# A change to a kernel

A Trainium2 kernel in raw Bass for eight cores. Each change is traced through the code before it is run; then its result is given, and at the end why.

## The inputs

From the reference program:

~~~python
D_MODEL = 2048
BATCH = 4
SEQ = 2048
DEPTH = 1
CHUNK = 64
HGRN_WIDTH = D_MODEL // 2
HGRN_HEAD_DIM = 128
HGRN_HEADS = HGRN_WIDTH // HGRN_HEAD_DIM
GMLP_WIDTH = D_MODEL // 2
GMLP_CHUNK = 128
GMLP_HEADS = 8
GMLP_HEAD_DIM = GMLP_WIDTH // GMLP_HEADS
D_FF = 4 * D_MODEL
PLE_DIM = 256
EPS = 1e-6
kernel_name = "hybrid_hgrn2_gmlp_gated_block"
def setup_inputs(seed: int = 0) -> dict:
    key = jax.random.key(seed)
    ks = jax.random.split(key, 24)
    f32 = jnp.float32
    n_in = 4 * HGRN_WIDTH + 2 * GMLP_WIDTH + 2 * D_MODEL
    def nrm(k, shape, fan_in):
        return jax.random.normal(k, shape, f32) * (fan_in ** -0.5)
    def gain(k, shape):
        return 1.0 + 0.02 * jax.random.normal(k, shape, f32)
    return {
        "x": jax.random.normal(ks[0], (BATCH, SEQ, D_MODEL), f32),
        "p": jax.random.normal(ks[1], (DEPTH, BATCH, SEQ, PLE_DIM), f32),
        "norm_mix": gain(ks[2], (DEPTH, D_MODEL)),
        "w_in": nrm(ks[3], (DEPTH, D_MODEL, n_in), D_MODEL),
        "lb_logits": 0.1 * jax.random.normal(ks[4], (DEPTH + 1, HGRN_WIDTH), f32),
        "hgrn_norm": gain(ks[5], (DEPTH, HGRN_HEAD_DIM)),
        "w_a_out": nrm(ks[6], (DEPTH, HGRN_WIDTH, D_MODEL), HGRN_WIDTH),
        "gmlp_ln_g": gain(ks[7], (DEPTH, GMLP_WIDTH)),
        "gmlp_ln_b": 0.02 * jax.random.normal(ks[8], (DEPTH, GMLP_WIDTH), f32),
        "w_spatial": nrm(ks[9], (DEPTH, GMLP_HEADS, GMLP_CHUNK, GMLP_CHUNK), GMLP_CHUNK),
        "b_spatial": gain(ks[10], (DEPTH, GMLP_HEADS, GMLP_CHUNK)),
        "w_b_out": nrm(ks[11], (DEPTH, GMLP_WIDTH, D_MODEL), GMLP_WIDTH),
        "w_o": nrm(ks[12], (DEPTH, D_MODEL, D_MODEL), D_MODEL),
        "norm_ffn": gain(ks[13], (DEPTH, D_MODEL)),
        "w_ff1": nrm(ks[14], (DEPTH, D_MODEL, D_FF), D_MODEL),
        "w_ff2": nrm(ks[15], (DEPTH, D_FF, D_MODEL), D_FF),
        "norm_ple": gain(ks[16], (DEPTH, D_MODEL)),
        "w_ple_gate": nrm(ks[17], (DEPTH, D_MODEL, D_MODEL), D_MODEL),
        "w_ple_proj": nrm(ks[18], (DEPTH, PLE_DIM, D_MODEL), PLE_DIM),
        "norm_final": gain(ks[19], (D_MODEL,)),
    }
~~~

## The kernel

This version passes the check below. Parts that the changes do not touch are left out, as marked.

~~~python
from contextlib import ExitStack
import numpy as np
import concourse.bass as bass
import concourse.mybir as mybir
from concourse.bass_utils import run_bass_kernel_spmd
F32 = mybir.dt.float32
BF16 = mybir.dt.bfloat16
AF = mybir.ActivationFunctionType
ALU = mybir.AluOpType
D = 2048
T = 1024
NH = 8
EPS = 1e-6
NSLOT = 4
BLK = 4096
C_GMIX, C_GFFN, C_GPLE, C_GFIN, C_L0, C_L1, C_HN, C_LNG, C_LNB, C_ID, C_MASK, NCV = 0, 16, 32, 48, 64, 72, 80, 81, 89, 97, 225, 353
def weight_blocks():
    blks = []
    for k in range(2):
        blks.append(("w_in", k * 1024, 1024, [(4096, 512)]))
    for j in range(2, 4):
        blks.append(("w_in", 0, D, [(4096 + j * 256, 256)]))
    for a in range(2):
        for k in range(2):
            blks.append(("w_in", k * 1024, 1024, [(2048 + a * 512, 512)]))
    for h in range(NH):
        blks.append(("w_in", 0, D, [(1024 + h * 128, 128), (h * 128, 128)]))
        blks.append(("w_in", 0, D, [(3072 + h * 128, 128)]))
    for a in range(2):
        for k in range(2):
            blks.append(("w_in", k * 1024, 1024, [(5120 + a * 512, 512)]))
    for n in range(16):
        blks.append(("w_in", 0, D, [(6144 + n * 128, 128), (8192 + n * 128, 128)]))
        blks.append(("w_ab", 0, 1024, [(n * 128, 128)]))
    for j in range(8):
        blks.append(("w_o", 0, D, [(j * 256, 256)]))
    for q in range(4):
        for j in range(8):
            blks.append(("w_ff1", 0, D, [(q * 2048 + j * 256, 256)]))
        for j in range(8):
            blks.append(("w_ff2", q * 2048, D, [(j * 256, 256)]))
    blks.append(("w_ple_proj", 0, 256, [(0, 2048)]))
    for j in range(8):
        blks.append(("w_ple_gate", 0, D, [(j * 256, 256)]))
    return blks
NBLK = 4 + 4 + 16 + 4 + 32 + 8 + 64 + 1 + 8
# ... lines 47 to 63 left out
LOADS = load_order()
LOAD_AT = {what: i for i, (what, blk, n) in enumerate(LOADS)}
def pack_weights(ws):
    blks = weight_blocks()
    out = np.zeros((len(blks), 128, BLK), np.float32)
    for i, (name, r0, K, cols) in enumerate(blks):
# ... lines 70 to 77 left out
        W = ws[name]
# ... lines 79 to 82 left out
class Signal:
    def __init__(self, nc, marks, name, step=1):
        self.sem = nc.alloc_semaphore(name=name)
        self.step, self.value = step, 0
        self.marks = marks.setdefault(name, {})
    def on(self, *event):
        self.value += self.step
        self.marks[event] = self.value
        return self.sem, self.step
    def also(self, *event):
        self.marks[event] = self.value
    def after(self, *event):
        return self.sem, self.marks.get(event, 1)
def mixer_order():
    out = [("V", 1, i) for i in range(8)] + [("V", 0, i) for i in range(8)] + [("V", 2, i) for i in range(8)]
    values = [(i + j, a) for i in (0, 4) for a in range(2) for j in range(4)]
    for X in range(10):
        a, b = X - 2, X - 1
        for k in range(8):
            if 0 <= a < NH:
                out += [[("attn", a, 0), ("spre", a)], [("attn", a, 1), ("kv", a, 0)],
                        [("kv", a, 1), ("intra", a, 0), ("intra", a, 1)], [("inter", a, 0), ("inter", a, 1), ("sqo", a)],
                        [("on", a)], [], [], []][k]
            if k == 4:
                if 0 <= b < NH:
                    out.append(("ek", b))
                if 0 <= a < NH:
                    out.append(("oln", a))
                if 0 <= b < NH:
                    out.append(("decay", b))
                if 0 <= a < NH:
                    out.append(("onorm", a))
                if X < NH:
                    out.append(("logf", X))
            if 0 <= b < NH:
                out += [[], [], [], [], [], [], [("tk", b)], [("tkp", b)]][k]
            if X < NH:
                out.append([("fp", X, 0), ("fp", X, 1), ("f", X, 0), ("f", X, 1), ("q", X, 0), ("q", X, 1), ("g", X, 0),
                            ("g", X, 1)][k])
                if X == 5 and k < 7:
                    out += [("V", 3, k)] if k < 6 else [("V", 3, 6), ("V", 3, 7)]
            else:
                g = 8 * (X - 8) + k
                out.append(("v", *values[g]))
                if g == 1:
                    out.append(("wmask", 0))
                if g in (2, 3):
                    out.append(("bt", g - 2))
                if g >= 2 and values[g - 2][1]:
                    out.append(("vn", values[g - 2][0]))
                if g and values[g - 1][1]:
                    out.append(("vst", values[g - 1][0]))
                out += [("sp", h, 0) for h in {10: (0,), 12: (1, 2), 13: (3, 4), 14: (5, 6), 15: (7,)}.get(g, ())]
    out += [("vn", 6), ("vst", 7)]
    out.append(("vn", 7))
    return out
def emit(marks):
    nc = bass.Bass("TRN2", target_bir_lowering=False)
    xT_d = nc.dram_tensor("xT", [D, T], F32, kind="ExternalInput").ap()
    xpT_d = nc.dram_tensor("xpT", [D, T], F32, kind="ExternalInput").ap()
    pT_d = nc.dram_tensor("pT", [256, T], F32, kind="ExternalInput").ap()
    wb_d = nc.dram_tensor("wb", [NBLK, 128, BLK], F32, kind="ExternalInput").ap()
    cv_d = nc.dram_tensor("cvec", [128, NCV], F32, kind="ExternalInput").ap()
    bsp_d = nc.dram_tensor("bsprow", [1, 1024], F32, kind="ExternalInput").ap()
    wsp_d = nc.dram_tensor("wspT", [128, 1024], F32, kind="ExternalInput").ap()
    grow_d = nc.dram_tensor("gainrow", [1, D], F32, kind="ExternalInput").ap()
    out_d = nc.dram_tensor("outT", [128, 16384], F32, kind="ExternalOutput").ap()
    es = ExitStack()
    RX = es.enter_context(nc.sbuf_tensor("RX", [128, 16384], F32))
    RH = es.enter_context(nc.sbuf_tensor("RH", [128, 16384], BF16))
    RP = es.enter_context(nc.sbuf_tensor("RP", [128, 16384], BF16))
    RQ = es.enter_context(nc.sbuf_tensor("RQ", [128, 16384], BF16))
    RW = es.enter_context(nc.sbuf_tensor("RW", [128, NSLOT * BLK], BF16))
    RC = es.enter_context(nc.sbuf_tensor("RC", [128, 3712], F32))
    PS = [es.enter_context(nc.psum_tensor(f"ps{i}", [128, 512], F32)) for i in range(8)]
    PE = Signal(nc, marks, "pe_done")
    ACT = Signal(nc, marks, "act_done")
    DVE = Signal(nc, marks, "dve_done")
    POOL = Signal(nc, marks, "pool_done")
    CVL = Signal(nc, marks, "cv_loaded", 16)
    WL = [Signal(nc, marks, f"w_loaded{s}", 16) for s in range(NSLOT)]
    UL = [Signal(nc, marks, f"u_loaded{p}", 16) for p in range(6)]
    U2L = [Signal(nc, marks, f"u2_loaded{p}", 16) for p in range(2)]
    XL = [Signal(nc, marks, f"x_loaded{i}", 16) for i in range(9)]
    XPL = [Signal(nc, marks, f"xp_loaded{i}", 16) for i in range(8)]
    BSPL = Signal(nc, marks, "bsp_loaded", 16)
    WSPL = Signal(nc, marks, "wsp_loaded", 16)
    PPL = Signal(nc, marks, "pp_loaded", 16)
    PGL = [Signal(nc, marks, f"pg_loaded{j}", 16) for j in range(4, 8)]
    XRL = [Signal(nc, marks, f"xr_loaded{i}", 16) for i in range(8)]
    GRL = Signal(nc, marks, "gain_row_loaded", 16)
    PTL = Signal(nc, marks, "pt_loaded", 16)
    OUTL = Signal(nc, marks, "out_stored", 16)
    block = es.enter_context(nc.Block())
    def c3(ap, t=1024):
        return ap.rearrange("p (c t) -> p c t", t=t)
    XT = c3(RX[:, :])
    HT = c3(RH[:, :])
    RPv = c3(RP[:, :])
    RQv = c3(RQ[:, :])
    WS = [RW[:, s * BLK:(s + 1) * BLK] for s in range(NSLOT)]
    CV = RC[:, 0:NCV]
    RSTD = RC[:, 360:1384]
    RSTDH = [RSTD[:, 0:512], RSTD[:, 512:1024]]
    SQ = [RC[:, 1384 + i * 256:1384 + (i + 1) * 256].bitcast(BF16) for i in range(2)]
    ACC = RC[:, 1896:2920]
    RSTDP = [RC[:, 1896:2408], RC[:, 3200:3712]]
    RSTDPT = RC[:, 3136:3144]
    RMASK = RC[:, 2408:2920].bitcast(BF16)
    ONESB = RC[:, 2920:2984].bitcast(BF16)
    IDB = RC[:, 2984:3048].bitcast(BF16)
    LB = RC[:, 3048:3056]
    OML = RC[:, 3056:3064]
    LBM1 = RC[:, 3064:3072]
    STATS = [RC[:, 3072 + i * 32:3072 + (i + 1) * 32] for i in range(2)]
    MISC = RC[:, 3192:3200]
    EPSC = MISC[:, 1:2]
    MHALF = MISC[:, 2:3]
    MASKF = CV[:, C_MASK:C_MASK + 128]
    def half(hf):
        return slice(hf * 512, (hf + 1) * 512)
    XPIECES = [(0, 1), (1, 2)] + [(c, c + 2) for c in range(2, 16, 2)]
    UPIECES = [0, 2, 4, 8, 12, 14]
    def piece_of(c):
        return next(i for i, (c0, c1) in enumerate(XPIECES) if c0 <= c < c1)
    def rxf(at, n=1024):
        return RX[:, at:at + n]
    def rxb(at, n=1024):
        return RX[:, at:at + n // 2].bitcast(BF16)
    VP = c3(rxb(0, 4096))
    SGP = [rxf(2048), rxf(3072)]
    BBP = rxf(4096)
    SGM = [rxf(5120), rxf(6144)]
    EK = rxf(7168)
    KHTP = rxb(8192)
    KPTOK = rxb(8704)
    KT = [rxb(9216), rxb(9728)]
    QT = [rxb(10240), rxb(10752)]
    ZG = [rxb(11264), rxb(11776)]
    KTOK = rxb(12288)
    ATS = rxb(12800)
    TB = [rxb(13312 + 64 * i, 128) for i in range(8)]
    UF = [rxf(13824 + 128 * i, 128) for i in range(3)]
    WD, BM, BL = rxf(14208, 8), rxf(14216, 8), rxf(14224, 1)
    BBM = rxf(14336)
    QQ = rxf(15360)
    VM = c3(RQ[:, 0:8192])
    OZ = c3(RQ[:, 0:8192])
    UU = c3(RQ[:, 8192:16384])
    UR = [RQ[:, i * 1024:(i + 1) * 1024].bitcast(F32) for i in range(8)]
    BT = ACC
    TMPS = [RP[:, i * 1024:(i + 1) * 1024].bitcast(F32) for i in range(2)]
    WSP = RP[:, 2048:3072]
    wsp3 = WSP.rearrange("p (h t) -> p h t", t=128)
    GVT = [RP[:, 4096 + i * 2048:4096 + (i + 1) * 2048].bitcast(F32) for i in range(2)] + [rxf(5120), rxf(2048)]
    VTG = c3(RP[:, 8192:16384])
    TMPA = [[RX[:, at + i * 512:at + (i + 1) * 512] for i in range(4)] for at in (14336, 7168)]
    PTB = c3(RP[:, 0:2048])
    WPP = RP[:, 4096:8192]
    wpp3 = c3(WPP, 2048)
    PG = [RP[:, 8192:12288], RP[:, 12288:16384], RQ[:, 0:4096], RQ[:, 4096:8192]]
    PARTS = [(0, 512), (512, 896)]
    ROWS = slice(896, 1024)
    COLS = [(0, 512), (512, 1024), (1024, 1536), (1536, 1792), (1792, 2048)]
    XR = RQ[:, 8192:12288].bitcast(F32)
    GROW = RQ[:, 12288:16384].bitcast(F32)
    SS = RC[:, 3136:3144]
    RT = SS[:, 7:8]
    RROW = MISC[:, 4:5]
    FINISH = {19 + k: [(c, 0) for c in range(k * 14 // 13, (k + 1) * 14 // 13)] for k in range(13)}
    FINISH_ROWS = [(0, 3), (3, 5), (5, 10), (10, 12), (12, 13), (13, 16)]
    GT = [RP[:, 2048 + i * 1024:2048 + (i + 1) * 1024].bitcast(F32) for i in range(2)]
    ORDER = mixer_order()
    LAST_TOTAL = {"xp": ("total", "x"), "wo": ("on", NH - 1), ("f2", 3): ("total", "wo")}
    UG = [(n, hf) for n in range(8) for hf in range(2)]
    U_TURN = [g for pair in zip(UG[8:], UG[4:8] + UG[:4]) for g in pair]
    def banks():
        out = {("u", n, hf): k if k < 8 else (k - 6) % 4 for k, (n, hf) in enumerate(UG)}
        p, small = 10, 0
        for st in ORDER:
            if st[0] in ("V", "fp", "f", "q", "g", "v", "bt"):
                out[st] = p % 4
                p += 1
            elif st[0] in ("tkp", "tk", "spre", "attn", "kv") or st[0] == "sp" and st[1] < 2:
                out[st] = 4 + small % 2
                small += 1
            elif st[0] == "sp":
                out[st] = 4 + st[1] % 4
            elif st[0] == "on":
                out[st] = 4 + small % 2
        return out
    BANK = banks()
    V_LOAD = [("V", 0), ("V", 1), ("V", 0), ("V", 2)]
    def frees(st):
        at = LOAD_AT
        if st[0] == "u" and st[1] < 4:
            return [at["u", 0], at["u", 1]] if st[1] == 3 and st[2] else []
        if st[0] == "u":
            return [at["u", st[1] // 2]] if st[1] % 2 and st[2] else []
        if st[0] == "V" and st[2] == 7 and st[1]:
            w = V_LOAD[st[1]]
            return [at[(*w, 0)], at[(*w, 1)]]
        if st[0] == "q" and st[2]:
            return [at["fq", st[1]]]
        if st[0] == "g" and st[2]:
            return [at["g", st[1]]]
        if st[0] == "v" and st[1] == 7:
            return [at["v", st[2], 0], at["v", st[2], 1]]
        return []
    def loaded(*what):
        j = LOAD_AT[what]
        return WL[j % NSLOT].after("w", j)
    def slot(*what):
        return WS[LOAD_AT[what] % NSLOT]
    def pe_program(e):
        freed = {}
        def take(bank):
            if bank in freed:
                sig, event = freed[bank]
                e.wait_ge(*sig.after(*event))
        def group(out, w3, cs, src, ts, kc=16):
            for c in range(kc):
                ins = e.matmul(out, w3[:, c, cs], src[:, c, ts], start=c == 0, stop=c == kc - 1)
            return ins
        def total(tag, at, halves=(0, 1)):
            for hf in halves:
                take(at + hf)
                e.wait_ge(*DVE.after("acc", tag, 15, hf))
                e.matmul(PS[at + hf][:, :], ONESB, SQ[hf], start=True, stop=True).then_inc(*PE.on("total", tag, hf))
                freed[at + hf] = (ACT, ("rstd_ln", tag, hf))
        e.wait_ge(*DVE.after("consts"))
        for c in range(16):
            e.wait_ge(*DVE.after("raw", c))
            if c in UPIECES:
                e.wait_ge(*UL[UPIECES.index(c)].after("w"))
            w3 = c3(slot("u", c // 8), 512)
            for n, hf in UG[:8]:
                ins = e.matmul(PS[BANK["u", n, hf]][:, :], w3[:, c % 8, n * 128:(n + 1) * 128], RPv[:, c, half(hf)],
                               start=c == 0, stop=c == 15)
                if c == 15:
                    ins.then_inc(*PE.on("u", n, hf))
                    freed[BANK["u", n, hf]] = (ACT, ("ur", n, hf))
                    for j in frees(("u", n, hf)):
                        PE.also("w_free", j)
        total("x", 0)
        for n, hf in UG[8:]:
            bank = BANK["u", n, hf]
            if (n, hf) == (6, 0):
                e.wait_ge(*loaded("u", 3))
            take(bank)
            w3 = c3(slot("u", n // 2), 256)
            for c in range(16):
                if (n, hf) == (4, 0) and c % 8 == 0:
                    e.wait_ge(*U2L[c // 8].after("w"))
                ins = e.matmul(PS[bank][:, :], w3[:, c, (n % 2) * 128:(n % 2 + 1) * 128], RPv[:, c, half(hf)],
                               start=c == 0, stop=c == 15)
            ins.then_inc(*PE.on("u", n, hf))
            freed[bank] = (ACT, ("u", n, hf))
            for j in frees(("u", n, hf)):
                PE.also("w_free", j)
        def spatial(h, g4, bank):
            take(bank)
            if h == 0:
                e.wait_ge(*DVE.after("vn", g4 * 4 + 3))
            for ii in range(4):
                i = g4 * 4 + ii
                ins = e.matmul(PS[bank][:, ii * 128:(ii + 1) * 128], VTG[:, i, h * 128:(h + 1) * 128], wsp3[:, h, :],
                               start=True, stop=True)
            ins.then_inc(*PE.on("sp", h, g4))
            freed[bank] = (DVE, ("spb", h, g4))
        for st in ORDER:
            kind, h = st[0], st[1]
            bank = BANK.get(st)
            if kind == "V":
# ... lines 357 to 365 left out
                if i == 0 and grp != 2:
                    for k in range(2):
                        e.wait_ge(*loaded(*V_LOAD[grp], k))
                src = HT if grp < 2 else RPv
                wide = [c3(slot(*V_LOAD[grp], k), 512) for k in range(2)]
                take(bank)
                for c in range(16):
                    if grp == 1 and i % 4 == 0:
                        e.wait_ge(*DVE.after("norm", c, i // 4))
                    if grp == 2 and i == 0:
                        e.wait_ge(*DVE.after("rawp", c))
# ... lines 377 to 469 left out
        def gate(n, hf, k):
            bank = ((2 * n + hf) % 2) * 4 + 2 * k
            take(bank)
            group(PS[bank][:, :], c3(slot("mg", n), 256), slice(k * 128, (k + 1) * 128), HT, half(hf)).then_inc(
                *PE.on("gb" if k else "ga", n, hf))
            freed[bank] = (ACT, ("sgb" if k else "sga", n, hf))
        def branch(n, hf, k):
            bank = ((2 * n + hf) % 2) * 4 + 2 * k + 1
            take(bank)
            w3 = c3(slot("mab", n)[:, k * 1024:(k + 1) * 1024], 128)
            group(PS[bank][:, :], w3, slice(0, 128), UU if k else OZ, half(hf), 8).then_inc(*PE.on("yb" if k else "ya", n, hf))
            freed[bank] = (DVE, ("mb" if k else "ma", n, hf))
# ... lines 482 to 518 left out
        def pair4():
            nonlocal turn
            turn += 1
            return ((turn - 1) % 3) * 2
# ... lines 523 to 547 left out
        def total_part(s, at):
            w = PARTS[s][1] - PARTS[s][0]
            take(at)
            e.wait_ge(*DVE.after("accp", 15, s))
            e.matmul(PS[at][:, 0:w], ONESB, SQ[s][:, 0:w], start=True, stop=True).then_inc(*PE.on("totalp", s))
            freed[at] = (ACT, ("rstdp_ln", s))
# ... lines 554 to 594 left out
        for a, (c0, c1) in enumerate(COLS):
# ... lines 596 to 613 left out
    def act_program(e):
        e.wait_ge(*DVE.after("lbd"))
        e.activation(out=LB, in_=LBM1, func=AF.Sigmoid).then_inc(*ACT.on("lb"))
        def square(tag, n, hf):
            if n:
                if n >= 2:
                    e.wait_ge(*DVE.after("acc", tag, n - 1, hf))
                elif tag in LAST_TOTAL:
                    e.wait_ge(*PE.after(*LAST_TOTAL[tag], hf))
            elif tag in LAST_TOTAL:
                e.wait_ge(*PE.after(*LAST_TOTAL[tag], hf))
            e.activation(out=SQ[hf] if n else ACC[:, half(hf)], in_=XT[:, n, half(hf)], func=AF.Square,
                         scale=D ** -0.5).then_inc(*ACT.on("sq", tag, n, hf))
        def rstd(tag, at, to, users=(), halves=(0, 1)):
            for hf in halves:
                e.wait_ge(*PE.after("total", tag, hf))
                if users:
                    e.wait_ge(*DVE.after(*users, hf))
                e.activation(out=to[hf], in_=PS[at + hf][:, :], func=AF.Ln, bias=EPSC).then_inc(*ACT.on("rstd_ln", tag, hf))
            for hf in halves:
                e.wait_ge(*ACT.after("rstd_ln", tag, hf))
                e.activation(out=to[hf], in_=to[hf], func=AF.Exp, scale=-0.5).then_inc(*ACT.on("rstd", tag, hf))
        for c in range(16):
            e.wait_ge(*XL[piece_of(c)].after("x"))
            for hf in range(2):
                square("x", c, hf)
        def raw_u(n, hf):
            e.wait_ge(*PE.after("u", n, hf))
            e.activation(out=UR[2 * n + hf], in_=PS[BANK["u", n, hf]][:, :], func=AF.Copy).then_inc(*ACT.on("ur", n, hf))
        for n, hf in UG[:4]:
            raw_u(n, hf)
        rstd("x", 0, RSTDH)
        for n, hf in UG[4:8]:
            raw_u(n, hf)
        for n, hf in U_TURN:
            e.wait_ge(*DVE.after("um", n, hf))
            e.activation(out=UU[:, n, half(hf)], in_=UR[2 * n + hf] if n < 4 else PS[BANK["u", n, hf]][:, :],
                         func=AF.Gelu).then_inc(*ACT.on("u", n, hf))
        for st in ORDER:
            kind, h = st[0], st[1]
            ps = PS[BANK[st]][:, :] if st in BANK else None
            if kind == "V":
                grp, i = st[1], st[2]
                to = (VM[:, 0:4, :], VM[:, 4:8, :], VP, VP)[grp][:, :, i * 128:(i + 1) * 128]
                if grp == 2 and i == 0:
                    rstd("xp", 6, RSTDP)
                    e.wait_ge(*PE.after("totalt"))
                    e.activation(out=RSTDPT, in_=PS[4][:, 0:8], func=AF.Ln, bias=EPSC).then_inc(*ACT.on("rstdt_ln"))
                    e.wait_ge(*ACT.after("rstdt_ln"))
                    e.activation(out=RSTDPT, in_=RSTDPT, func=AF.Exp, scale=-0.5).then_inc(*ACT.on("rstdt"))
                    e.wait_ge(*ACT.after("rstdt"))
                    e.wait_ge(*DVE.after("rawp", 15))
                if grp == 3 and i == 0:
                    e.wait_ge(*PE.after("spre", 3))
                e.wait_ge(*PE.after(*st))
                e.activation(out=to, in_=ps.rearrange("p (h d) -> p h d", d=128), func=AF.Copy,
                             scale=RSTDPT[:, i:i + 1] if grp >= 2 else 1.0).then_inc(*ACT.on(*st))
                if grp == 0:
                    e.wait_ge(*XPL[i].after("x"))
                    for c in (2 * i, 2 * i + 1):
                        for hf in range(2):
# ... lines 675 to 773 left out
        def after_add(tag, gcol):
            for n in range(16):
                for hf in range(2):
                    e.wait_ge(*DVE.after("xadd", tag, n, hf))
                    square(tag, n, hf)
                    e.activation(out=HT[:, n, half(hf)], in_=XT[:, n, half(hf)], func=AF.Copy,
                                 scale=CV[:, gcol + n:gcol + n + 1]).then_inc(*ACT.on("ht", tag, n, hf))
# ... lines 781 to 802 left out
        def square_part(n, s):
            t0, t1 = PARTS[s]
            e.wait_ge(*DVE.after("xadd", "pg", n, s))
            e.wait_ge(*(DVE.after("accp", n - 1, s) if n >= 2 else PE.after("total", ("f2", 3), s)))
            if n == 1 and s == 1:
                e.wait_ge(*PE.after("rt"))
            e.activation(out=SQ[s][:, 0:t1 - t0] if n else ACC[:, 512 * s:512 * s + t1 - t0], in_=XT[:, n, t0:t1],
                         func=AF.Square, scale=D ** -0.5).then_inc(*ACT.on("sqp", n, s))
        def rstd_part(s):
            t0, t1 = PARTS[s]
            e.wait_ge(*PE.after("totalp", s))
            e.wait_ge(*DVE.after("gt1", 15, s))
            e.activation(out=RSTD[:, t0:t1], in_=PS[6 + s][:, 0:t1 - t0], func=AF.Ln, bias=EPSC).then_inc(*ACT.on("rstdp_ln", s))
            e.wait_ge(*ACT.after("rstdp_ln", s))
            e.activation(out=RSTD[:, t0:t1], in_=RSTD[:, t0:t1], func=AF.Exp, scale=-0.5).then_inc(*ACT.on("rstdp", s))
# ... lines 818 to 829 left out
        def ln_table(k):
            e.activation(out=MISC[:, 3:4], in_=EPSC, func=AF.Ln).then_inc(*ACT.on("ln_table", k))
        def row_sigmoid(a):
            c0, c1 = COLS[a]
            e.wait_ge(*PE.after("rpg", a))
            if a < 2:
                e.wait_ge(*DVE.after("xadd", "pg", 14 + a, 1))
            else:
                e.wait_ge(*(POOL if a < 5 else DVE).after("radd", a - 2))
            e.activation(out=GT[a % 2][:, 0:c1 - c0], in_=PS[((16 * 9 + 32 + a) % 3) * 2][:, 0:c1 - c0], func=AF.Sigmoid,
                         scale=RT).then_inc(*ACT.on("rsig", a))
        def row_square(a):
            c0, c1 = COLS[a]
            e.wait_ge(*(POOL if a < 3 else DVE).after("radd", a))
            col = a + 1 if a < 4 else 6
            if a >= 2:
                e.wait_ge(*ACT.after("rsq", a - 2))
            e.activation(out=SQ[a % 2][:, 0:c1 - c0], in_=XR[:, c0:c1], func=AF.Square, scale=D ** -0.5,
                         accum_out=SS[:, col:col + 1]).then_inc(*ACT.on("rsq", a))
# ... lines 849 to 868 left out
        for c0, c1, a in ((512, 1024, 1), (1024, 1280, 2)):
            e.wait_ge(*POOL.after("rgain", a))
            e.activation(out=XR[:, c0:c1], in_=XR[:, c0:c1], func=AF.Copy, scale=RROW).then_inc(*ACT.on("rfin", c1))
    def project_bank(k):
        return lambda n: ((16 * k + n) % 3) * 2
    def dve_program(e):
        e.memset(EPSC, EPS).then_inc(*DVE.on("epsc"))
        e.memset(MHALF, -0.5).then_inc(*DVE.on("mhalf"))
        e.memset(ONESB, 1.0).then_inc(*DVE.on("ones"))
# ... lines 878 to 880 left out
        e.wait_ge(*ACT.after("lb"))
        e.tensor_scalar(out=OML, in0=LB, scalar1=-1.0, scalar2=1.0, op0=ALU.mult, op1=ALU.add).then_inc(*DVE.on("oml"))
        e.tensor_scalar(out=LBM1, in0=LB, scalar1=-1.0, scalar2=None, op0=ALU.add).then_inc(*DVE.on("lbm1"))
        def accumulate(tag, n, hf):
            acc = ACC[:, half(hf)]
            e.wait_ge(*ACT.after("sq", tag, n, hf))
            if n >= 2:
                e.wait_ge(*DVE.after("acc", tag, n - 1, hf))
            e.tensor_tensor(out=SQ[hf] if n == 15 else acc, in0=acc, in1=SQ[hf], op=ALU.add).then_inc(
                *DVE.on("acc", tag, n, hf))
        def rstd(tag):
            for hf in range(2):
                e.wait_ge(*ACT.after("rstd", tag, hf))
        for c in range(16):
            e.wait_ge(*XL[piece_of(c)].after("x"))
            e.tensor_scalar(out=RPv[:, c, :], in0=XT[:, c, :], scalar1=CV[:, C_GMIX + c:C_GMIX + c + 1], scalar2=None,
                            op0=ALU.mult).then_inc(*DVE.on("raw", c))
            for hf in range(2):
                if c >= 2:
                    accumulate("x", c - 1, hf)
        for hf in range(2):
            accumulate("x", 15, hf)
        def normalise(dst, tag, c, hf):
            e.scalar_tensor_tensor(out=dst[:, c, half(hf)], in0=XT[:, c, half(hf)], scalar=CV[:, C_GMIX + c:C_GMIX + c + 1],
                                   in1=RSTD[:, half(hf)], op0=ALU.mult, op1=ALU.mult).then_inc(*DVE.on(tag, c, hf))
        def u_scale(n, hf):
            if n < 4:
                at = UR[2 * n + hf]
                e.wait_ge(*ACT.after("ur", n, hf))
            else:
                at = PS[BANK["u", n, hf]][:, :]
                e.wait_ge(*PE.after("u", n, hf))
            e.tensor_tensor(out=at, in0=at, in1=RSTD[:, half(hf)], op=ALU.mult).then_inc(*DVE.on("um", n, hf))
        rstd("x")
        for hf in range(2):
            for c in range(16):
                normalise(HT, "norm", c, hf)
                if hf == 0:
                    u_scale(*U_TURN[c])
        e.wait_ge(*PE.after("u", 7, 1))
        for c in range(16):
            e.wait_ge(*XPL[c // 2].after("x"))
            e.tensor_scalar(out=RPv[:, c, :], in0=XT[:, c, :], scalar1=CV[:, C_GMIX + c:C_GMIX + c + 1], scalar2=None,
# ... lines 924 to 927 left out
        for c in (14, 15):
            for hf in range(2):
                accumulate("xp", c, hf)
        e.wait_ge(*DVE.after("acc", "xp", 15, 1))
        e.memset(RMASK, 1.0).then_inc(*DVE.on("rmask1"))
        e.wait_ge(*DVE.after("rmask1"))
        e.memset(RMASK[:, 0::128], 0.0).then_inc(*DVE.on("rmask"))
        e.wait_ge(*DVE.after("rawp", 15))
        for hf in range(2):
# ... lines 937 to 942 left out
        def lower(p0, t0):
            m = MASKF[p0:p0 + 64, t0:128]
            return bass.AP(m.tensor, m.offset, [[m.ap[0][0], 64], [0, 4], [1, 128 - t0]])
        def spatial(h, g4, bank):
            tmp = TMPS[h % 2]
            bt = BT[:, h * 128:h * 128 + 1]
            bt_bc = bass.AP(bt.tensor, bt.offset, [[bt.ap[0][0], 128], [0, 4], [1, 128]])
            e.wait_ge(*PE.after("sp", h, g4))
            if (h, g4) == (0, 0):
                e.wait_ge(*DVE.after("bt", 1))
            if h + g4 >= 2:
                e.wait_ge(*DVE.after("spm", (h - 2) % 8, g4 if h >= 2 else 0))
            e.scalar_tensor_tensor(out=tmp.rearrange("p (i t) -> p i t", t=128),
                                   in0=PS[bank][:, :].rearrange("p (i t) -> p i t", t=128),
                                   scalar=CV[:, C_LNG + h:C_LNG + h + 1], in1=bt_bc, op0=ALU.mult, op1=ALU.add).then_inc(
                                       *DVE.on("spb", h, g4))
            e.wait_ge(*DVE.after("spb", h, g4))
            e.wait_ge(*ACT.after("u", h, g4))
            e.tensor_tensor(out=UU[:, h, half(g4)], in0=UU[:, h, half(g4)], in1=tmp, op=ALU.mult).then_inc(*DVE.on("spm", h, g4))
        for st in ORDER:
# ... lines 963 to 1079 left out
        def merge(n, hf):
            g = (2 * n + hf) % 2
            b0 = g * 4
            ta, tb = TMPA[n == 1][2 * g], TMPA[n == 1][2 * g + 1]
            e.wait_ge(*ACT.after("sga", n, hf))
            e.wait_ge(*PE.after("ya", n, hf))
            e.tensor_tensor(out=ta, in0=ta, in1=PS[b0 + 1][:, :], op=ALU.mult).then_inc(*DVE.on("ma", n, hf))
            e.wait_ge(*ACT.after("sgb", n, hf))
            e.wait_ge(*PE.after("yb", n, hf))
            e.tensor_tensor(out=tb, in0=tb, in1=PS[b0 + 3][:, :], op=ALU.mult).then_inc(*DVE.on("mb", n, hf))
            e.wait_ge(*DVE.after("mb", n, hf))
            e.tensor_tensor(out=RPv[:, n, half(hf)], in0=ta, in1=tb, op=ALU.add).then_inc(*DVE.on("m", n, hf))
# ... lines 1092 to 1113 left out
        before = "wo"
# ... lines 1115 to 1127 left out
        def finish(c, s):
            t0, t1 = PARTS[s]
            if c == 0:
                e.wait_ge(*ACT.after("rstdp", s))
            e.scalar_tensor_tensor(out=XT[:, c, t0:t1], in0=XT[:, c, t0:t1], scalar=CV[:, C_GFIN + c:C_GFIN + c + 1],
                                   in1=RSTD[:, t0:t1], op0=ALU.mult, op1=ALU.mult).then_inc(*DVE.on("fin", c, s))
        def accumulate_part(n, s):
            w = PARTS[s][1] - PARTS[s][0]
            acc = ACC[:, 512 * s:512 * s + w]
            e.wait_ge(*ACT.after("sqp", n, s))
            if n >= 2:
                e.wait_ge(*DVE.after("accp", n - 1, s))
            e.tensor_tensor(out=SQ[s][:, 0:w] if n == 15 else acc, in0=acc, in1=SQ[s][:, 0:w], op=ALU.add).then_inc(
                *DVE.on("accp", n, s))
        rstd(("f2", 3))
        for t in range(32):
# ... lines 1144 to 1167 left out
            e.wait_ge(*ACT.after("ht", ("f2", 3), n, s))
            e.tensor_tensor(out=XT[:, n, t0:t1], in0=XT[:, n, t0:t1], in1=gt, op=ALU.add).then_inc(*DVE.on("xadd", "pg", n, s))
        accumulate_part(15, 1)
        for c in (14, 15):
            finish(c, 0)
        for a, (c0, c1) in enumerate(COLS):
# ... lines 1174 to 1178 left out
            e.wait_ge(*PE.after("rpp", a))
            e.tensor_tensor(out=gt, in0=gt, in1=PS[((16 * 9 + 32 + a) % 3) * 2 + 1][:, 0:c1 - c0], op=ALU.mult).then_inc(
                *DVE.on("rgt", a))
            if a >= 3:
# ... lines 1183 to 1185 left out
                e.wait_ge(*ACT.after("xr", 3))
                e.tensor_tensor(out=XR[:, c0:c1], in0=XR[:, c0:c1], in1=gt, op=ALU.add).then_inc(*DVE.on("radd", a))
        e.wait_ge(*ACT.after("rsq", 3))
        e.tensor_reduce(out=SS[:, 5:6], in_=SS[:, 0:5], axis=mybir.AxisListType.X, op=ALU.add).then_inc(*DVE.on("rbias"))
        for c in range(*FINISH_ROWS[5]):
            finish(c, 1)
        e.wait_ge(*ACT.after("rrow"))
        for c0, c1, a in ((0, 512, 0), (1280, 1792, 3)):
            e.wait_ge(*POOL.after("rgain", a))
            e.tensor_scalar(out=XR[:, c0:c1], in0=XR[:, c0:c1], scalar1=RROW, scalar2=None, op0=ALU.mult).then_inc(
                *DVE.on("rfin", c1))
        e.scalar_tensor_tensor(out=XR[:, 1792:2048], in0=XR[:, 1792:2048], scalar=RROW, in1=GROW[:, 1792:2048], op0=ALU.mult,
                               op1=ALU.mult).then_inc(*DVE.on("rfin", 2048))
    def pool_program(e):
        def load(j):
            if j >= NSLOT:
                e.wait_ge(*PE.after("w_free", j - NSLOT))
            what, blk, n = LOADS[j]
            e.dma_start(out=c3(WS[j % NSLOT][:, 0:n], 2048), in_=c3(wb_d[blk][:, 0:n], 2048)).then_inc(*WL[j % NSLOT].on("w", j))
        for p, (c, behind) in enumerate(zip(UPIECES, (None, None, 0, 2, 6, 8))):
            c1 = (UPIECES + [16])[p + 1]
            cols = slice(c % 8 * 512, (c1 - 1) % 8 * 512 + 512)
            if behind is not None:
                e.wait_ge(*XL[piece_of(behind)].after("x"))
            e.dma_start(out=WS[c // 8][:, cols], in_=wb_d[c // 8][:, cols]).then_inc(*UL[p].on("w"))
        e.wait_ge(*XL[piece_of(13)].after("x"))
        for p in range(2):
            cols = slice(p * 2048, (p + 1) * 2048)
            e.dma_start(out=WS[2][:, cols], in_=wb_d[2][:, cols]).then_inc(*U2L[p].on("w"))
        load(3)
        for j in range(4, 8):
            load(j)
        nxt = 8
        for st in ORDER:
# ... lines 1220 to 1232 left out
            if kind == "vst":
                sv = STATS[h % 2]
                e.wait_ge(*DVE.after("vstat", h))
                e.tensor_tensor(out=sv[:, 18:19], in0=sv[:, 17:18], in1=EPSC, op=ALU.add).then_inc(*POOL.on("veps", h))
                e.wait_ge(*POOL.after("veps", h))
                e.tensor_tensor(out=sv[:, 18:19], in0=sv[:, 18:19], in1=MHALF, op=ALU.pow).then_inc(*POOL.on("vrs", h))
# ... lines 1239 to 1241 left out
        for j in range(nxt, len(LOADS)):
# ... lines 1243 to 1246 left out
            if j == LOAD_AT["f2", 3, 2]:
                e.dma_start(out=c3(WPP, 2048), in_=c3(wb_d[132], 2048)).then_inc(*PPL.on("w"))
            if j in (LOAD_AT["f2", 3, 4], LOAD_AT["f2", 3, 6]):
                k = (j - LOAD_AT["f2", 3, 4]) // 2
                e.dma_start(out=c3(PG[k], 2048), in_=c3(wb_d[137 + k], 2048)).then_inc(*PGL[k].on("w"))
        e.wait_ge(*PE.after(("f2", 3), 15, 1))
        for k in (2, 3):
            e.dma_start(out=c3(PG[k], 2048), in_=c3(wb_d[137 + k], 2048)).then_inc(*PGL[k].on("w"))
        e.wait_ge(*DVE.after("rteps"))
        e.tensor_tensor(out=RT, in0=RT, in1=MHALF, op=ALU.pow).then_inc(*POOL.on("rt"))
        def row_gain(a):
            c0, c1 = COLS[a]
            e.wait_ge(*ACT.after("rsq", a))
            e.tensor_tensor(out=XR[:, c0:c1], in0=XR[:, c0:c1], in1=GROW[:, c0:c1], op=ALU.mult).then_inc(*POOL.on("rgain", a))
        e.wait_ge(*GRL.after("row"))
        e.wait_ge(*ACT.after("xr", 3))
        for a in range(3):
            c0, c1 = COLS[a]
            e.wait_ge(*DVE.after("rgt", a))
            e.tensor_tensor(out=XR[:, c0:c1], in0=XR[:, c0:c1], in1=GT[a % 2][:, 0:c1 - c0], op=ALU.add).then_inc(
                *POOL.on("radd", a))
            if a:
# ... lines 1269 to 1271 left out
    def sp_program(e):
# ... lines 1273 to 1275 left out
        for i, (c0, c1) in enumerate(XPIECES):
            if i == 1:
                e.wait_ge(*XL[0].after("x"))
            e.dma_start(out=XT[:, c0:c1, :], in_=xv[:, c0:c1, :]).then_inc(*XL[i].on("x"))
        for i in range(8):
            e.wait_ge(*DVE.after("norm", 2 * i + 1, 1))
            e.dma_start(out=XT[:, 2 * i:2 * i + 2, :], in_=xpv[:, 2 * i:2 * i + 2, :]).then_inc(*XPL[i].on("x"))
        e.wait_ge(*DVE.after("scanm", 7))
# ... lines 1284 to 1287 left out
        e.wait_ge(*PE.after(("f2", 3), 15, 1))
        e.dma_start(out=GROW, in_=bass.AP(grow_d.tensor, 0, [[0, 128], [1, D]])).then_inc(*GRL.on("row"))
        for s in range(2):
            t0, t1 = PARTS[s]
# ... lines 1292 to 1310 left out
def build_program():
    marks = {}
    emit(marks)
    return emit(marks)
# ... lines 1315 to 1344 left out
    for core in range(8):
        b, half = core // 2, core % 2
# ... lines 1347 to 1354 left out
def unpack_out(o):
    rows = []
    for t0, t1 in ((0, 512), (512, 896)):
        rows.append(o[:, 16 * t0:16 * t1].reshape(128, 16, t1 - t0).transpose(2, 1, 0).reshape(t1 - t0, D))
    rows.append(o[:, 14336:16384])
    return np.concatenate(rows, axis=0)
_NC_CACHE = {}
def kernel(**inputs):
    maps = make_in_maps(inputs)
    if "nc" not in _NC_CACHE:
        _NC_CACHE["nc"] = build_program()
    res = run_bass_kernel_spmd(_NC_CACHE["nc"], maps, core_ids=list(range(8)))
    out = np.empty((4, 2 * T, D), np.float32)
    for core in range(8):
        b, half = core // 2, core % 2
        out[b, half * T:(half + 1) * T, :] = unpack_out(np.asarray(res.results[core]["outT"]))
    return out
~~~

## The check

Each version is built for the chip and then run in the instruction-level simulator with its race detector on. The run must end, and the outputs must be finite and agree with the reference within bounds. A version can fail by a data race, a semaphore race, a deadlock, NaN or inf, wrong values, a read of memory that it has not written, or a refusal by the build. The simulator fills memory that was never written with NaN and refuses most reads of bytes that still belong to an earlier tile. The race detector takes semaphore waits and drains, with what follows from them, as order. Queue order serves between TensorE's matmuls and transposes, except in the row-tile case below; on another engine it does not order a compute instruction's write after an earlier compute instruction's read, whatever the distance. It also counts as data races, when nothing orders them, two engines on one PSUM bank and 32-partition quadrant, reads included; two matmuls from different row tiles of one tiling mode into one bank and quadrant; and two Pool instructions in which different Q7 cores both read or both write the same 16 partitions, the cores being counted from each operand's start partition. A wait on an engine's compute instruction covers its earlier compute instructions. Most reads of SBUF or PSUM bytes last written under another tensor's name are refused, padding included.

## Change 1, to the kernel above

~~~diff
--- before.py
+++ after.py
@@ -16,10 +16,8 @@
 C_GMIX, C_GFFN, C_GPLE, C_GFIN, C_L0, C_L1, C_HN, C_LNG, C_LNB, C_ID, C_MASK, NCV = 0, 16, 32, 48, 64, 72, 80, 81, 89, 97, 225, 353
 def weight_blocks():
     blks = []
-    for k in range(2):
-        blks.append(("w_in", k * 1024, 1024, [(4096, 512)]))
-    for j in range(2, 4):
-        blks.append(("w_in", 0, D, [(4096 + j * 256, 256)]))
+    for k, a in ((0, 0), (0, 1), (1, 1), (1, 0)):
+        blks.append(("w_in", k * 1024, 1024, [(4096 + a * 512, 512)]))
     for a in range(2):
         for k in range(2):
             blks.append(("w_in", k * 1024, 1024, [(2048 + a * 512, 512)]))
@@ -161,8 +159,7 @@
     POOL = Signal(nc, marks, "pool_done")
     CVL = Signal(nc, marks, "cv_loaded", 16)
     WL = [Signal(nc, marks, f"w_loaded{s}", 16) for s in range(NSLOT)]
-    UL = [Signal(nc, marks, f"u_loaded{p}", 16) for p in range(6)]
-    U2L = [Signal(nc, marks, f"u2_loaded{p}", 16) for p in range(2)]
+    UL = [Signal(nc, marks, f"u_loaded{p}", 16) for p in range(9)]
     XL = [Signal(nc, marks, f"x_loaded{i}", 16) for i in range(9)]
     XPL = [Signal(nc, marks, f"xp_loaded{i}", 16) for i in range(8)]
     BSPL = Signal(nc, marks, "bsp_loaded", 16)
@@ -202,7 +199,9 @@
     def half(hf):
         return slice(hf * 512, (hf + 1) * 512)
     XPIECES = [(0, 1), (1, 2)] + [(c, c + 2) for c in range(2, 16, 2)]
-    UPIECES = [0, 2, 4, 8, 12, 14]
+    UPIECES = [(0, 0, 2, None), (0, 2, 4, None), (0, 4, 8, 0), (1, 0, 4, 4), (1, 4, 8, 6), (2, 0, 4, 8), (2, 4, 8, 10),
+               (3, 0, 4, 12), (3, 4, 8, 14)]
+    UFIRST = {(j, c0): p for p, (j, c0, c1, x) in enumerate(UPIECES)}
     def piece_of(c):
         return next(i for i, (c0, c1) in enumerate(XPIECES) if c0 <= c < c1)
     def rxf(at, n=1024):
@@ -255,9 +254,11 @@
     ORDER = mixer_order()
     LAST_TOTAL = {"xp": ("total", "x"), "wo": ("on", NH - 1), ("f2", 3): ("total", "wo")}
     UG = [(n, hf) for n in range(8) for hf in range(2)]
-    U_TURN = [g for pair in zip(UG[8:], UG[4:8] + UG[:4]) for g in pair]
+    U_A, U_B = UG[:8], UG[8:]
+    UR = UR[:4] + [ACC[:, 0:512], ACC[:, 512:1024], RSTDP[1], RC[:, 1384:1896]]
+    UPART = [UU[:, row, :].bitcast(F32) for row in (0, 4, 1, 5, 2, 6, 3, 7)]
     def banks():
-        out = {("u", n, hf): k if k < 8 else (k - 6) % 4 for k, (n, hf) in enumerate(UG)}
+        out = {("u", n, hf): (2, 3, 0, 1, 4, 5, 6, 7)[k] if k < 8 else k - 8 for k, (n, hf) in enumerate(UG)}
         p, small = 10, 0
         for st in ORDER:
             if st[0] in ("V", "fp", "f", "q", "g", "v", "bt"):
@@ -275,10 +276,6 @@
     V_LOAD = [("V", 0), ("V", 1), ("V", 0), ("V", 2)]
     def frees(st):
         at = LOAD_AT
-        if st[0] == "u" and st[1] < 4:
-            return [at["u", 0], at["u", 1]] if st[1] == 3 and st[2] else []
-        if st[0] == "u":
-            return [at["u", st[1] // 2]] if st[1] % 2 and st[2] else []
         if st[0] == "V" and st[2] == 7 and st[1]:
             w = V_LOAD[st[1]]
             return [at[(*w, 0)], at[(*w, 1)]]
@@ -311,35 +308,53 @@
                 e.matmul(PS[at + hf][:, :], ONESB, SQ[hf], start=True, stop=True).then_inc(*PE.on("total", tag, hf))
                 freed[at + hf] = (ACT, ("rstd_ln", tag, hf))
         e.wait_ge(*DVE.after("consts"))
-        for c in range(16):
+        def u_product(g, bank, j, c, start, stop):
+            w3 = c3(slot("u", j), 512)
+            n, hf = UG[g]
+            return e.matmul(PS[bank][:, :], w3[:, c % 8, (n % 4) * 128:(n % 4 + 1) * 128], RPv[:, c, half(hf)], start=start,
+                            stop=stop)
+        for c in range(8):
             e.wait_ge(*DVE.after("raw", c))
-            if c in UPIECES:
-                e.wait_ge(*UL[UPIECES.index(c)].after("w"))
-            w3 = c3(slot("u", c // 8), 512)
-            for n, hf in UG[:8]:
-                ins = e.matmul(PS[BANK["u", n, hf]][:, :], w3[:, c % 8, n * 128:(n + 1) * 128], RPv[:, c, half(hf)],
-                               start=c == 0, stop=c == 15)
+            if (0, c) in UFIRST:
+                e.wait_ge(*UL[UFIRST[0, c]].after("w"))
+            if c < 6:
+                for g in range(8):
+                    u_product(g, g, 0, c, c == 0, False)
+        for g in range(8):
+            for c in (6, 7):
+                ins = u_product(g, g, 0, c, False, c == 7)
+            ins.then_inc(*PE.on("up", *UG[g]))
+            freed[g] = (ACT, ("up", *UG[g]))
+        PE.also("w_free", LOAD_AT["u", 0])
+        for c0 in (0, 4):
+            e.wait_ge(*UL[UFIRST[1, c0]].after("w"))
+            for g in range(8, 16):
+                if c0 == 0:
+                    take(g - 8)
+                for c in range(c0, c0 + 4):
+                    ins = u_product(g, g - 8, 1, c, c == 0, False)
+        ins.then_inc(*PE.on("w_free", LOAD_AT["u", 1]))
+        for c in range(8, 16):
+            e.wait_ge(*DVE.after("raw", c))
+            if (2, c - 8) in UFIRST:
+                e.wait_ge(*UL[UFIRST[2, c - 8]].after("w"))
+            for g in range(8, 16):
+                ins = u_product(g, g - 8, 2, c, False, c == 15)
                 if c == 15:
-                    ins.then_inc(*PE.on("u", n, hf))
-                    freed[BANK["u", n, hf]] = (ACT, ("ur", n, hf))
-                    for j in frees(("u", n, hf)):
-                        PE.also("w_free", j)
+                    ins.then_inc(*PE.on("u", *UG[g]))
+                    freed[g - 8] = (ACT if g < 12 else DVE, ("ur", *UG[g]))
+        PE.also("w_free", LOAD_AT["u", 2])
         total("x", 0)
-        for n, hf in UG[8:]:
-            bank = BANK["u", n, hf]
-            if (n, hf) == (6, 0):
-                e.wait_ge(*loaded("u", 3))
+        for g in range(8):
+            bank = BANK[("u", *UG[g])]
             take(bank)
-            w3 = c3(slot("u", n // 2), 256)
-            for c in range(16):
-                if (n, hf) == (4, 0) and c % 8 == 0:
-                    e.wait_ge(*U2L[c // 8].after("w"))
-                ins = e.matmul(PS[bank][:, :], w3[:, c, (n % 2) * 128:(n % 2 + 1) * 128], RPv[:, c, half(hf)],
-                               start=c == 0, stop=c == 15)
-            ins.then_inc(*PE.on("u", n, hf))
-            freed[bank] = (ACT, ("u", n, hf))
-            for j in frees(("u", n, hf)):
-                PE.also("w_free", j)
+            for c in range(8, 16):
+                if g == 0 and (3, c - 8) in UFIRST:
+                    e.wait_ge(*UL[UFIRST[3, c - 8]].after("w"))
+                ins = u_product(g, bank, 3, c, c == 8, c == 15)
+            ins.then_inc(*PE.on("u", *UG[g]))
+            freed[bank] = (ACT, ("u", *UG[g]))
+        PE.also("w_free", LOAD_AT["u", 3])
         def spatial(h, g4, bank):
             take(bank)
             if h == 0:
@@ -637,18 +652,22 @@
             e.wait_ge(*XL[piece_of(c)].after("x"))
             for hf in range(2):
                 square("x", c, hf)
-        def raw_u(n, hf):
+            if c == 7:
+                for g, (n, hf) in enumerate(U_A):
+                    e.wait_ge(*PE.after("up", n, hf))
+                    e.activation(out=UPART[g], in_=PS[g][:, :], func=AF.Copy).then_inc(*ACT.on("up", n, hf))
+        e.activation(out=MISC[:, 3:4], in_=EPSC, func=AF.Ln).then_inc(*ACT.on("ln_table_x"))
+        for g, (n, hf) in enumerate(U_B[:4]):
             e.wait_ge(*PE.after("u", n, hf))
-            e.activation(out=UR[2 * n + hf], in_=PS[BANK["u", n, hf]][:, :], func=AF.Copy).then_inc(*ACT.on("ur", n, hf))
-        for n, hf in UG[:4]:
-            raw_u(n, hf)
+            e.activation(out=UR[g], in_=PS[g][:, :], func=AF.Copy).then_inc(*ACT.on("ur", n, hf))
         rstd("x", 0, RSTDH)
-        for n, hf in UG[4:8]:
-            raw_u(n, hf)
-        for n, hf in U_TURN:
-            e.wait_ge(*DVE.after("um", n, hf))
-            e.activation(out=UU[:, n, half(hf)], in_=UR[2 * n + hf] if n < 4 else PS[BANK["u", n, hf]][:, :],
-                         func=AF.Gelu).then_inc(*ACT.on("u", n, hf))
+        def gelu(groups):
+            for n, hf in groups:
+                e.wait_ge(*DVE.after("um", n, hf))
+                e.activation(out=UU[:, n, half(hf)], in_=PS[BANK["u", n, hf]][:, :] if n < 4 else UR[2 * n + hf - 8],
+                             func=AF.Gelu).then_inc(*ACT.on("u", n, hf))
+        gelu(U_A[:4])
+        GELU_AT = {("V", 1, 3): U_A[4:], ("V", 1, 4): U_B[:4], ("V", 1, 5): U_B[4:]}
         for st in ORDER:
             kind, h = st[0], st[1]
             ps = PS[BANK[st]][:, :] if st in BANK else None
@@ -663,11 +682,14 @@
                     e.activation(out=RSTDPT, in_=RSTDPT, func=AF.Exp, scale=-0.5).then_inc(*ACT.on("rstdt"))
                     e.wait_ge(*ACT.after("rstdt"))
                     e.wait_ge(*DVE.after("rawp", 15))
+                if grp == 0 and i == 0:
+                    e.wait_ge(*ACT.after("u", 7, 1))
                 if grp == 3 and i == 0:
                     e.wait_ge(*PE.after("spre", 3))
                 e.wait_ge(*PE.after(*st))
                 e.activation(out=to, in_=ps.rearrange("p (h d) -> p h d", d=128), func=AF.Copy,
                              scale=RSTDPT[:, i:i + 1] if grp >= 2 else 1.0).then_inc(*ACT.on(*st))
+                gelu(GELU_AT.get(st, ()))
                 if grp == 0:
                     e.wait_ge(*XPL[i].after("x"))
                     for c in (2 * i, 2 * i + 1):
@@ -905,19 +927,29 @@
                                    in1=RSTD[:, half(hf)], op0=ALU.mult, op1=ALU.mult).then_inc(*DVE.on(tag, c, hf))
         def u_scale(n, hf):
             if n < 4:
-                at = UR[2 * n + hf]
-                e.wait_ge(*ACT.after("ur", n, hf))
-            else:
                 at = PS[BANK["u", n, hf]][:, :]
                 e.wait_ge(*PE.after("u", n, hf))
+                e.wait_ge(*ACT.after("up", n, hf))
+                e.tensor_tensor(out=at, in0=at, in1=UPART[2 * n + hf], op=ALU.add).then_inc(*DVE.on("ua", n, hf))
+                e.wait_ge(*DVE.after("ua", n, hf))
+            else:
+                at = UR[2 * n + hf - 8]
+                e.wait_ge(*(ACT if n < 6 else DVE).after("ur", n, hf))
             e.tensor_tensor(out=at, in0=at, in1=RSTD[:, half(hf)], op=ALU.mult).then_inc(*DVE.on("um", n, hf))
+        e.wait_ge(*DVE.after("acc", "x", 15, 1))
+        for g, (n, hf) in enumerate(U_B[4:]):
+            e.wait_ge(*PE.after("u", n, hf) if g < 3 else PE.after("total", "x", 1))
+            e.tensor_copy(out=UR[4 + g], in_=PS[4 + g][:, :]).then_inc(*DVE.on("ur", n, hf))
         rstd("x")
-        for hf in range(2):
-            for c in range(16):
-                normalise(HT, "norm", c, hf)
-                if hf == 0:
-                    u_scale(*U_TURN[c])
-        e.wait_ge(*PE.after("u", 7, 1))
+        for c in range(16):
+            normalise(HT, "norm", c, 0)
+            if c in (6, 9, 12, 15):
+                u_scale(*U_A[(c - 6) // 3])
+        for c in range(16):
+            normalise(HT, "norm", c, 1)
+        for n, hf in U_A[4:] + U_B:
+            u_scale(n, hf)
+        e.wait_ge(*PE.after("u", 3, 1))
         for c in range(16):
             e.wait_ge(*XPL[c // 2].after("x"))
             e.tensor_scalar(out=RPv[:, c, :], in0=XT[:, c, :], scalar1=CV[:, C_GMIX + c:C_GMIX + c + 1], scalar2=None,
@@ -1202,17 +1234,10 @@
                 e.wait_ge(*PE.after("w_free", j - NSLOT))
             what, blk, n = LOADS[j]
             e.dma_start(out=c3(WS[j % NSLOT][:, 0:n], 2048), in_=c3(wb_d[blk][:, 0:n], 2048)).then_inc(*WL[j % NSLOT].on("w", j))
-        for p, (c, behind) in enumerate(zip(UPIECES, (None, None, 0, 2, 6, 8))):
-            c1 = (UPIECES + [16])[p + 1]
-            cols = slice(c % 8 * 512, (c1 - 1) % 8 * 512 + 512)
+        for p, (j, c0, c1, behind) in enumerate(UPIECES):
             if behind is not None:
                 e.wait_ge(*XL[piece_of(behind)].after("x"))
-            e.dma_start(out=WS[c // 8][:, cols], in_=wb_d[c // 8][:, cols]).then_inc(*UL[p].on("w"))
-        e.wait_ge(*XL[piece_of(13)].after("x"))
-        for p in range(2):
-            cols = slice(p * 2048, (p + 1) * 2048)
-            e.dma_start(out=WS[2][:, cols], in_=wb_d[2][:, cols]).then_inc(*U2L[p].on("w"))
-        load(3)
+            e.dma_start(out=WS[j][:, c0 * 512:c1 * 512], in_=wb_d[j][:, c0 * 512:c1 * 512]).then_inc(*UL[p].on("w"))
         for j in range(4, 8):
             load(j)
         nxt = 8
@@ -1276,6 +1301,8 @@
         for i, (c0, c1) in enumerate(XPIECES):
             if i == 1:
                 e.wait_ge(*XL[0].after("x"))
+            if c0 == 8:
+                e.wait_ge(*XL[piece_of(6)].after("x"))
             e.dma_start(out=XT[:, c0:c1, :], in_=xv[:, c0:c1, :]).then_inc(*XL[i].on("x"))
         for i in range(8):
             e.wait_ge(*DVE.after("norm", 2 * i + 1, 1))
~~~

### Trace

1. Hunks, in order.
- `weight_blocks`: blocks 0–3 of wb become four 1024×512 pieces, as (k,a) = (0,0),(0,1),(1,1),(1,0).
- Semaphores: `UL` grows from 6 to 9 and `U2L` goes.
- `UPIECES` becomes nine tuples (slot, c0, c1, behind); `UFIRST` is new.
- `UR[4..7]` move to ACC halves, `RSTDP[1]` and RC 1384:1896. `UPART` covers the rows of UU. The u banks change.
- `frees` loses its u cases.
- PE: four phases (U_A over c 0–7, U_B over 0–7, U_B over 8–15, U_A over 8–15), with `total("x", 0)` before the last.
- ACT: "up" copies, a Ln into MISC[3], four "ur" copies, and gelus spread over V(1,3..5), plus a wait before V(0,0).
- DVE: an add "ua", copies "ur", a new order of norms, and a rawp wait on u(3,1).
- Pool: one loop of nine DMAs. SP: one extra XL wait.

2. Do the weights match the products? `u_product` takes columns `(n % 4) * 128` of slot j. Slot 0 is k=0, a=0 and serves n 0–3, c 0–7. Slot 1 is k=0, a=1 and serves n 4–7, c 0–7. Slot 2 is k=1, a=1 for c 8–15, with `c % 8`. Slot 3 is k=1, a=0 for n 0–3. Column base 4096 + a*512 + (n%4)*128 equals 4096 + n*128. The block count stays 4, so NBLK holds, and the shape (1024 rows, 512 columns) is one the packer already handled. The values agree.

3. Does PE ever read a piece before it lands? Slot 0 pieces begin at c 0, 2, 4, and PE waits at those c through `(0, c) in UFIRST`. Slot 1 waits at c0 0 and 4, slot 2 at c-8 = 0 and 4. Slot 3 waits at c = 8 and 12 inside g == 0, and the later g follow on PE. Each UL has one DMA and one +16, so no count mixes. DMA columns c0*512:c1*512 match the `c3(..., 512)` view.

4. Slot reuse: `load(4)` waits `w_free` 0, marked at up(3,1), the last read of slot 0. `w_free` 1 has its own increment on the last slot 1 matmul. `w_free` 2 falls on u(7,1), and `w_free` 3 on u(3,1). `load(3)` is gone, so WL[3] first counts at load 7; the value is tracked by `Signal.on`, and the only `loaded("u", 3)` shown is removed. This closes.

5. PSUM accumulation and banks. Phase one opens bank g at c == 0 and closes at c == 7. Phase two opens bank g-8 at c == 0 after `take(g - 8)`, which is ACT's up copy; `c == 0` is false for c0 = 4 and for slot 2. `total("x")` takes banks 0 and 1 after ACT ur(4,0) and ur(4,1). The last phase uses banks 2,3,0,1,4..7: bank 2 after ACT ur(5,0), bank 0 after rstd_ln x 0, bank 4 after DVE ur(6,0), bank 7 after DVE ur(7,1). Each group has a bank to itself, so the bank-wide clear of the written bits that the Trainium skill's PSUM page describes touches no other open group.

6. Can two engines meet in one bank? DVE's `ua` waits PE u and ACT up, then `um` waits `ua`. ACT gelu waits `um`. V(1,0) uses bank 10%4 = 2, freed by ACT u(0,0); V(1,1), V(1,2), V(1,3) use 3, 0, 1, freed by u(0,1), u(1,0), u(1,1). Banks 4–7 are read by gelu only after V(1,3). Total xp and totalt use 6, 7, 4 in group 2; their lines are partly left out. PE's V(0,0) is the ninth V and takes the bank of V(1,4), whose ACT copy follows those gelus. So ordering exists whatever those lines hold.

7. UPART aliasing: rows 0,4,1,5,2,6,3,7 belong to (0,0),(0,1),(1,0),(1,1),(2,0),(2,1),(3,0),(3,1). Gelu (0,0) writes half of row 0, which only ua(0,0) reads, before um(0,0). Does gelu(0,1) damage (0,1)'s partial? It writes row 0, while that partial is row 4. Gelu(1,0) writes row 1, read by ua(1,0) earlier. Rows 2 and 3 go the same way. Rows 4–7 are written by U_B gelus, which wait U_B `um`s issued after all U_A adds on DVE; a wait covers earlier ones. Closed. One row is 1024 bf16, exactly 512 fp32.

8. UR[4..7]. ACC halves: DVE copies after `DVE.after("acc", "x", 15, 1)`, past the last ACC read. UR[7] spans SQ[0] and SQ[1], which PE reads in total x; for g = 3 the copy waits `PE.after("total", "x", 1)`, covering total x 0 as well and u(7,1). UR[6] is RC 3200:3712, clear of MISC (ends 3200). No RSTDH overlap (360:1384). Indices: (4,0) gives 0 and (7,1) gives 7; ACT wrote n<6, DVE the rest, matching `ACT if n < 6 else DVE`.

9. Who overwrites them next? ACT's xp squares write ACC and SQ inside V(0,0). ACT queue order would not cover a write after an earlier read, but `e.wait_ge(*ACT.after("u", 7, 1))` stands before V(0,0). That wait also guards VM[:, 0:4] over UR[0..3] (RQ 0:4096). Group 1 writes RQ 4096:8192, which no UR uses now. RSTDP and RMASK writes come later still, the memset after acc xp 15.

10. Deadlock? ACT stops after square x 7 for up(0,0), which needs raw 7 and slot 0. DVE reaches raw 8, then accumulate 7, which needs square 7, already issued. Raw 9 follows; accumulate 8 then waits for ACT past the up copies, which need only raw 7. PE's U_B c 8..15 needs raw 15, fine. DVE ur(7,1) waits total x 1, which needs ACT ur(4,1) and acc 15, both earlier. Gelu after V(1,3) needs um(2,0), after all hf 1 norms; these need no later ACT step. PE V(1,4..6) needs banks freed by V(1,0..2), and V(1,7) by V(1,3), whose copy precedes that gelu. No cycle.

11. Raw overwrites: rawp rewrites RPv after `PE.after("u", 3, 1)`, now PE's last u group. SP's xp loads into XT wait norm(2i+1, 1), after all x squares (via acc and rstd). Its new wait on XL[piece_of(6)] precedes only c 8 onwards, and piece 6 is already issued.

12. Operand rules: `ua` has one PSUM input and one SBUF input, fp32 PSUM output; legal. The DVE copies are PSUM to SBUF. The Ln into MISC[3] reads EPSC, written by DVE's first memset and covered by the lbd wait if lbd follows it; the lbd line is left out, but LBM1 as Sigmoid's input comes after the three memsets as printed. No other engine touches MISC column 3 in shown lines.

13. Weighing: no fault followed. The riskiest new access is the reuse of SQ and ACC as UR, closed by the total x 1 wait (SQ) and the acc x 15 wait (ACC) on the way in and the ACT u(7,1) wait on the way out. The residual risk lies in left-out lines that might name a removed object. The forecast is that the version passes.

Verdict before the run: it passes the check (chance of passing: 88 in 100).

### Result

The version passed the check. It also gave the right result on a Trainium2 chip.

## Why change 1 passed

A near version failed with a data race:

~~~text
RaceCondition: Single-core race (core 0)
READ(RQ) without proper synchronization with prior op WRITE(RQ) which is Activation instruction #55, but this READ is only synchronized with Activation instructions through #50.
Prior Instruction I-11044 : ACT Activation out=[dt.bfloat16@RQ_set+4096:[[16384, 128], [1024, 4], [1, 128]]] in=[dt.float32@ps2_set:[[512, 128], [1, 512]], 0, 1, 0] func=ActivationFunctionType.Copy  update:S[act_done]++1
Current Instruction I-13136 : DVE TensorTensor out=[dt.float32@RQ_set+2048:[[8192, 128], [1, 512]]] in=[dt.float32@RQ_set+2048:[[8192, 128], [1, 512]], dt.float32@RC_set+360:[[3712, 128], [1, 512]]] op=AluOpType.mult  update:S[dve_done]++1
~~~

From that version to this one:

~~~diff
--- before.py
+++ after.py
@@ -256,4 +256,5 @@
     UG = [(n, hf) for n in range(8) for hf in range(2)]
     U_A, U_B = UG[:8], UG[8:]
+    UR = UR[:4] + [ACC[:, 0:512], ACC[:, 512:1024], RSTDP[1], RC[:, 1384:1896]]
     UPART = [UU[:, row, :].bitcast(F32) for row in (0, 4, 1, 5, 2, 6, 3, 7)]
     def banks():
@@ -682,4 +683,6 @@
                     e.wait_ge(*ACT.after("rstdt"))
                     e.wait_ge(*DVE.after("rawp", 15))
+                if grp == 0 and i == 0:
+                    e.wait_ge(*ACT.after("u", 7, 1))
                 if grp == 3 and i == 0:
                     e.wait_ge(*PE.after("spre", 3))
@@ -934,6 +937,7 @@
                 e.wait_ge(*(ACT if n < 6 else DVE).after("ur", n, hf))
             e.tensor_tensor(out=at, in0=at, in1=RSTD[:, half(hf)], op=ALU.mult).then_inc(*DVE.on("um", n, hf))
+        e.wait_ge(*DVE.after("acc", "x", 15, 1))
         for g, (n, hf) in enumerate(U_B[4:]):
-            e.wait_ge(*PE.after("u", n, hf))
+            e.wait_ge(*PE.after("u", n, hf) if g < 3 else PE.after("total", "x", 1))
             e.tensor_copy(out=UR[4 + g], in_=PS[4 + g][:, :]).then_inc(*DVE.on("ur", n, hf))
         rstd("x")
~~~

The weakest place is where the U_B results wait in SBUF for `um` and the gelu. `mixer_order` emits group 1 first, and ACT's V(1,0) copy into `VM[:, 4:8, :]` (RQ bf16 4096:8192) comes before the U_B gelus, which follow V(1,4) and V(1,5). On DVE the U_B `um` multiplies come after all 32 normalises. V(1,0) needs only the hf 0 ones.

The line that keeps this right is `UR = UR[:4] + [ACC[:, 0:512], ACC[:, 512:1024], RSTDP[1], RC[:, 1384:1896]]`. No held value then lies in RQ 4096:8192.

In the near version `UR[4]` was still RQ bf16 4096:5120. The message shows ACT writing RQ+4096 from ps2, which is V(1,0) in bank 10 % 4 = 2. The DVE multiply at fp32 offset 2048 with RC+360 is um(6,0).

Counting ACT increments: lb 1, squares 33, up 41, `ln_table_x` 42, ur 46, rstd 50, four gelus 54, V(1,0) 55. The highest ACT count that DVE has waited for by then is rstd's, the message's #50 (its later waits on `up` and `ur` ask for lower counts), and nothing ordered #55 with the read. The rule, from the check and the message, is that only waits, drains and what follows from them order two engines. The Trainium skill likewise calls unsynchronised access by independent engines a real hazard.

The trace in hindsight. The forecast was right. Step 9 decided it with "Group 1 writes RQ 4096:8192, which no UR uses now", exactly the range of the near version's race. Step 8 placed the moved buffers correctly: RC 1896:2920, 3200:3712 and 1384:1896. Step 13 named the reuse of SQ and ACC as the riskiest access; the run that failed shows the old RQ placement as the danger that the move removes. Steps 6 and 12 leaned partly on left-out lines (the group 2 totals, the `lbd` line), and step 2 on the partly printed packer. The pass settles those doubts for this version, and the separate chip result shows right values there.

To carry over. When results are held longer in a shared SBUF buffer so that a consumer can run later, list every write to that range in the real issue order, and check that the last held read is waited for before the first one or that the ranges are disjoint.
